# A change to a kernel

A Trainium2 kernel in raw Bass. Each change is traced through the code before it is run; then its result is given, and at the end why.

## The inputs

From the reference program:

~~~python
D_MODEL = 1024
BATCH = 1
SEQ = 512
DEPTH = 2
DEC_BATCH = 8
DEC_SEQ = 1
PAST_LEN = 1024
PAGE_SIZE = 128
HEAD_DIM = 64
D_MIX = D_MODEL
SB_HEADS = D_MIX // (4 * HEAD_DIM)
RET_HEADS = D_MIX // (4 * HEAD_DIM)
NSA_HEADS = D_MIX // (2 * HEAD_DIM)
NSA_KV = NSA_HEADS // 4
NSA_REP = NSA_HEADS // NSA_KV
D_SB = SB_HEADS * HEAD_DIM
D_RET = RET_HEADS * HEAD_DIM
D_NSA = NSA_HEADS * HEAD_DIM
D_NSA_KV = NSA_KV * HEAD_DIM
D_FF = 4 * D_MODEL
ROPE_THETA = 500000.0
ROT_DIM = HEAD_DIM // 4
RET_THETA = 10000.0
RET_CHUNK = 128
Q_BLOCK = 128
BLK_CMP = 32
BLK_SEL = 64
TOP_N = 16
WINDOW = 512
FORCE_SCORE = 1.0e4
NEG = -1.0e30
EPS = 1e-6
kernel_name = 'hymba_style_sb_retention_nsa_decoder_step'
~~~

The reference program's inputs, by name, type and shape:

~~~text
x_prompt: float32 [1, 512, 1024]
x_sample: float32 [8, 1, 1024]
cache_sb_k: float32 [2, 80, 128, 4, 64]
cache_sb_v: float32 [2, 80, 128, 4, 64]
cache_cmp_k: float32 [2, 80, 128, 2, 64]
cache_cmp_v: float32 [2, 80, 128, 2, 64]
cache_slc_k: float32 [2, 80, 128, 2, 64]
cache_slc_v: float32 [2, 80, 128, 2, 64]
state_win_k: float32 [2, 8, 512, 2, 64]
state_win_v: float32 [2, 8, 512, 2, 64]
state_ret: float32 [2, 8, 4, 64, 64]
page_table: int32 [8, 8]
norm1_g: float32 [2, 1024]
w_in: float32 [2, 1024, 3096]
nsa_q_norm: float32 [2, 64]
nsa_k_norm: float32 [2, 3, 64]
cmp_pos_k: float32 [2, 32, 64]
cmp_pos_v: float32 [2, 32, 64]
cmp_w_k: float32 [2, 64, 64]
cmp_w_v: float32 [2, 64, 64]
w_out: float32 [2, 1024, 1024]
norm2_g: float32 [2, 1024]
w_up: float32 [2, 1024, 4096]
w_down: float32 [2, 4096, 1024]
~~~

## The kernel

This version passes the check below. Parts that the changes do not touch are left out, as marked.

~~~python
import math
from contextlib import ExitStack
import numpy as np
import concourse.bass as bass
from concourse import mybir
F32 = mybir.dt.float32
BF16 = mybir.dt.bfloat16
I32 = mybir.dt.int32
ALU = mybir.AluOpType
ACT = mybir.ActivationFunctionType
AXX = mybir.AxisListType.X
P = 128
D = 1024
KD = D // P
SEQ, NB, DEPTH = 512, 8, 2
PAST, PAGE, NPAGE = 1024, 128, 8
HD = 64
TILES = SEQ // P + 1
TOK = SEQ + NB
# ... lines 20 to 24 left out
SB_Q, SB_K, SB_V = 0, 256, 512
R_Q, R_K, R_V, R_G = 768, 1024, 1280, 1536
N_Q, C_K, C_V, S_K, S_V, W_K, W_V, N_G = 1792, 2304, 2432, 2560, 2688, 2816, 2944, 3072
T_SBQ, T_SBK, T_RQ, T_RK, T_NQ, T_SK, T_WK = 0, 2, 4, 6, 8, 12, 13
PACK = {0: 0, 1: 512, 3: 896, 2: 1024}
PACKED = 1280
IT_WIN, IT_KW, IT_K, IT_VW, IT_V, IT_WO, IT_UP, IT_DN, N_ITEMS = 0, 6, 7, 15, 16, 24, 26, 34, 42
# ... lines 32 to 97 left out
class Decoder:
    def __init__(self, nc, ctx, ins, outs, consts):
        self.nc, self.ctx, self.ins, self.outs, self.consts = nc, ctx, ins, outs, consts
        sb = self.sb
        self.x_res = sb("x_res", [P, TILES, D])
        self.xt = sb("xt", [P, KD * TOK])
        self.big = sb("big", [P, (FF // P) * TOK])
        self.tt = sb("tt", [P, 14, TOK])
        self.ring = sb("ring", [P, SLOTS, SLOT])
        self.cst = sb("cst", [P, N_KEEP])
        self.ident_b = sb("ident_b", [P, P], BF16)
        self.sb_neg_b = sb("sb_neg_b", [P, P], BF16)
# ... lines 110 to 117 left out
        self.phi_k = sb("phi_k", [P, P])
        self.phi_v = sb("phi_v", [P, P])
# ... lines 120 to 129 left out
        self.scr = sb("scr", [P, 3200])
# ... lines 131 to 133 left out
        self.ps = ctx.enter_context(nc.psum_tensor("ps", [P, 8, 512], F32))
        self.psf = self.ps[:].rearrange("p b n -> p (b n)")
        self.proj = self.big[:, 0:TILES * N_IN].rearrange("p (t n) -> p t n", n=N_IN)
# ... lines 137 to 140 left out
        self.slot_ready = [self.sem(f"slot{s}_ready") for s in range(SLOTS)]
        self.gathered = [[self.sem(f"slot{s}_{kind}_gathered") for kind in ("sb", "slc", "cmp")]
# ... lines 143 to 146 left out
        self.ret_state_in = self.sem("ret_state_in")
        self.n_out = 0
# ... lines 149 to 152 left out
    def sem(self, name):
        s = self.ctx.enter_context(self.nc.semaphore(name))
        self.layer_sems.append(s)
        return s
    def c(self, name):
        s, w = CONST_AT[name]
        return self.cst[:, s:s + w]
# ... lines 160 to 171 left out
    def slot(self, i):
        return self.ring[:, i % SLOTS, :]
# ... lines 174 to 210 left out
    def gather(self, pool, i):
        for s, v in self.freed[i - SLOTS]:
            pool.wait_ge(s, v)
        kv = "k" if i < IT_VW else "v"
        b = i - (IT_K if kv == "k" else IT_V)
        for kind, (cache, off, w) in enumerate((("sb", 0, 256), ("slc", 2048, 128), ("cmp", 3072, 128))):
            src = self.ins[f"cache_{cache}_{kv}"].rearrange("l n (s i) h d -> (l n s) (i h d)", s=16)
            pool.indirect_dma_start(out=self.slot(i)[:, off:off + 8 * w], out_offset=None, in_=src,
                                    in_offset=bass.IndirectOffsetOnAxis(ap=self.row_i[:, b:b + 1], axis=0)
                                    ).then_inc(self.gathered[i % SLOTS][kind], 16)
    def program(self):
        nc = self.nc
        self.n_pool = self.ins["cache_sb_k"].shape[1]
        self.setup()
        with nc.Fori(0, DEPTH) as l:
# ... lines 226 to 233 stand in the diff
            self.mlp_up()
            self.mlp_down()
            nc.gpsimd.dma_reset()
# ... lines 237 to 247 left out
            def _(sp):
                sp.dma_start(self.cst[:], self.consts[:, 0:N_KEEP]).then_inc(loaded, 16)
                sp.dma_start(stage, self.consts[:, N_KEEP:N_CONST]).then_inc(loaded, 16)
                with nc.allow_non_contiguous_dma("page table"):
                    for j in range(NPAGE):
                        sp.dma_start(self.pages[16 * j:16 * (j + 1), :],
                                     a["page_table"].rearrange("b j -> j b")[j].partition_broadcast(16)
                                     ).then_inc(loaded, 16)
                sp.dma_start(self.x_res[:, 0:4, :], a["x_prompt"][0].rearrange("(t p) n -> p t n", p=P)
                             ).then_inc(loaded, 16)
                sp.dma_start(self.x_res[0:NB, 4, :], a["x_sample"].rearrange("b s n -> (b s) n")).then_inc(loaded, 16)
                sp.wait_ge(loaded, 192)
# ... lines 260 to 283 left out
            def _(sp):
                sp.dma_start(o["y_prompt"][0].rearrange("(t p) n -> p t n", p=P), self.x_res[:, 0:4, :]
                             ).then_inc(stored, 16)
                sp.dma_start(o["y_sample"].rearrange("b s n -> (b s) n"), self.x_res[0:NB, 4, :]).then_inc(stored, 16)
                sp.wait_ge(stored, 32)
    def linker(self, eng, name):
        chain, n = self.sem(name), [0]
        def link(instr):
            n[0] += 1
            instr.then_inc(chain, 1)
            eng.wait_ge(chain, n[0])
        return link
# ... lines 296 to 300 left out
    def norm(self, name, gain, first=False):
        nc, l = self.nc, self.l
        x, ss = self.x_res, self.stat[:, 0:5]
        r, tmp = self.small[:, 8:13], self.small[:, 16:21]
        xn = self.scr[:, 0:2 * D].rearrange("p (i n) -> p i n", i=2)
        squares, var_ready, root = (self.sem(name + s) for s in ("_squares", "_var", "_root"))
        scaled, turned, copied = (self.sem(name + s) for s in ("_scaled", "_turned", "_copied"))
        with nc.Block() as block:
# ... lines 309 to 341 left out
            def _(act):
# ... lines 343 to 350 left out
                act.activation(r, ss, ACT.Ln).then_inc(root, 1)
# ... lines 352 to 381 left out
            def _(pe):
                ident = self.c("ident")
                for t in range(TILES):
                    n = rows(t)
                    pe.wait_ge(scaled, t + 1)
                    if t >= 2:
                        pe.wait_ge(copied, t - 1)
                    for k in range(KD):
                        ins = pe.transpose(self.ps[:, 2 * (t % 2) + k // 4, (k % 4) * P:(k % 4) * P + n],
                                           xn[0:n, t % 2, k * P:(k + 1) * P], ident[0:n, 0:n])
                    ins.then_inc(turned, 1)
# ... lines 393 to 401 left out
    def project(self):
        nc, l, pj = self.nc, self.l, self.proj
# ... lines 404 to 416 left out
        sq = self.spare[:, 0:896].rearrange("p (h d) -> p h d", d=HD)
# ... lines 418 to 424 left out
        with nc.Block() as block:
            @block.sync
            def _(sp):
                self.issue_until(sp, l, IT_KW + SLOTS)
# ... lines 429 to 469 left out
            def _(act):
                v = 0
                def copy_turned(t, dst, nblk, scaled):
# ... lines 473 to 476 left out
                    if scaled:
                        ins = act.activation(self.tt[:, dst:dst + scaled, cols(t)], src[:, 0:scaled, :], ACT.Copy,
                                             scale=HD ** -0.5)
# ... lines 480 to 484 left out
                for i, c in enumerate(CHUNKS):
# ... lines 486 to 500 left out
                    if c == 6:
# ... lines 502 to 508 left out
                        act.activation(rs, ms, ACT.Ln).then_inc(root, 1)
                        act.wait_ge(root, 1)
                        act.activation(rs, rs, ACT.Exp, scale=-0.5).then_inc(root, 1)
# ... lines 512 to 520 left out
            def _(dve):
# ... lines 522 to 535 left out
                dve.tensor_scalar(ms, ms, 1.0 / HD, EPS, ALU.mult, ALU.add).then_inc(var_ready, 1)
# ... lines 537 to 585 left out
    def store_heads(self, sp):
        o, l, pj = self.outs, self.l, self.proj
        lay = bass.ds(l, 1)
        for name, c0, w in (("sb_k", SB_K, 256), ("sb_v", SB_V, 256), ("cmp_k", C_K, P), ("cmp_v", C_V, P),
                            ("slc_k", S_K, P), ("slc_v", S_V, P), ("win_k", W_K, P), ("win_v", W_V, P)):
            dst = o["p_" + name][lay].rearrange("o b (t p) h d -> p (o b t) (h d)", p=P)
            sp.dma_start(dst, pj[:, 0:4, c0:c0 + w]).then_inc(self.outputs_done, 16)
            if name.startswith("win"):
                dst = o["s_" + name][lay, :, WIN - 1:WIN].rearrange("o b w h d -> (o b w) (h d)")
# ... lines 595 to 691 stand in the diff
        st_mm, st_ready, var_ready, root = (self.sem(s) for s in ("ret_state_mm", "ret_state", "ret_var", "ret_root"))
# ... lines 693 to 712 stand in the diff
        s_g = nc.dram_tensor("scratch_gates", [NB, 24], F32, kind="Internal").ap()
        self.s_q = nc.dram_tensor("scratch_sb_q", [NB, 256], F32, kind="Internal").ap()
        kw = self.spare[:, 0:1024].rearrange("p (i n) -> p i n", i=8)
        pl = self.spare[:, 1024:1056]
        self.kcmp_t = self.scr[:, 2912:2928]
        self.vcmp = self.scr[0:16, 3072:3200]
# ... lines 719 to 750 stand in the diff
                ins.then_inc(st_mm, 1)
                pe.wait_ge(built, 1)
                pe.wait_ge(st_new, 1)
                for b in range(NB):
                    for x in range(2):
                        ins = pe.matmul(self.ps[0:32, 4, 0:HD], self.q_wide[:, x * 256 + b * 32:x * 256 + b * 32 + 32],
                                        st[:, b, x, :], start=(b == 0 and x == 0), stop=(b == NB - 1 and x == 1))
# ... lines 758 to 781 stand in the diff
                act.activation(s_r, s_r, ACT.Exp, scale=-0.5).then_inc(s_root, 1)
            @block.vector
            def _(dve):
                link = self.linker(dve, "ret_dve_chain")
                for i in range(8):
                    kv, t = divmod(i, 4)
                    src = pj[:, t, (C_K, C_V)[kv]:(C_K, C_V)[kv] + P].rearrange("p (g d) -> p g d", g=2)
# ... lines 789 to 815 stand in the diff
                link(dve.tensor_copy(xc, sq.rearrange("p (t h) d -> p t h d", t=4)))
                link(dve.tensor_tensor(sq, sq, sq, ALU.mult))
# ... lines 818 to 827 stand in the diff
                self.refine_rsqrt(dve, link, r, var, tmp)
                link(dve.tensor_tensor(xc, xc, r.rearrange("p (t h) -> p t h", t=4).unsqueeze(3).broadcast_to(
                    [P, 4, 4, HD]), ALU.mult))
# ... lines 831 to 838 stand in the diff
                link(dve.tensor_reduce(s_mu, ov, AXX, ALU.add))
                link(dve.tensor_scalar(s_mu, s_mu, 1.0 / HD, None, ALU.mult))
                link(dve.tensor_tensor(ov, ov, s_mu.unsqueeze(2).broadcast_to([NB, 4, HD]), ALU.subtract))
                link(dve.tensor_tensor(s_sq, orow, orow, ALU.mult))
                link(dve.tensor_reduce(s_var, sv, AXX, ALU.add))
                dve.tensor_scalar(s_var, s_var, 1.0 / HD, EPS, ALU.mult, ALU.add).then_inc(s_var_ready, 1)
                dve.wait_ge(s_root, 2)
                self.refine_rsqrt(dve, link, s_r, s_var, s_tmp)
                link(dve.tensor_tensor(ov, ov, s_r.unsqueeze(2).broadcast_to([NB, 4, HD]), ALU.mult))
                link(dve.tensor_tensor(pj[0:NB, 4, R_Q:R_Q + 256], orow, pj[0:NB, 4, R_G:R_G + 256], ALU.mult))
            @block.sync
            def _(sp):
                src = a["state_ret"][lay].rearrange("o b (x h) d e -> (h d) (o b) x e", h=2)
                for x in range(2):
                    sp.dma_start(st[:, :, x, :], src[:, :, x, :]).then_inc(self.ret_state_in, 16)
# ... lines 854 to 859 stand in the diff
                    sp.dma_start(v_rows[h * HD:(h + 1) * HD].rearrange("p (y e) -> p y e", e=HD),
                                 src.partition_broadcast(HD)).then_inc(v_read, 16)
                with nc.allow_non_contiguous_dma("sample gates"):
                    sp.dma_start(self.gate_rows[:], s_g.rearrange("b (h c) -> (b h) c", c=3)).then_inc(v_read, 16)
                sp.wait_ge(v_read, 48)
                sp.wait_ge(st_new, 1)
                dst = o["s_ret"][lay].rearrange("o b (x h) d e -> (h d) (o b) x e", h=2)
                for x in range(2):
                    sp.dma_start(dst[:, :, x, :], st[:, :, x, :]).then_inc(self.outputs_done, 16)
                sp.wait_ge(o_copied, 1)
                sp.dma_start(s_o, osb).then_inc(o_stored, 16)
                sp.wait_ge(o_stored, 16)
                sp.dma_start(orow, s_o.rearrange("(b h) d -> b (h d)", b=NB)).then_inc(o_read, 16)
                sp.wait_ge(st_ready, 1)
                dst = o["p_ret"][lay].rearrange("o b h d e -> d (o b h) e")
                sp.dma_start(dst, state.rearrange("p (h e) -> p h e", h=4)).then_inc(self.outputs_done, 16)
                self.n_out += 48
                sp.wait_ge(o_read, 16)
                sp.wait_ge(self.outputs_done, self.n_out)
            @block.gpsimd
            def _(pool):
                pool.memset(self.q_wide[:], 0.0).then_inc(cleared, 1)
                pool.wait_ge(cleared, 1)
                for g in range(2):
                    p = slice(g * HD, (g + 1) * HD)
                    pool.tensor_copy(self.q_nsa[p, :, 4 * g:4 * g + 4],
                                     self.tt[p, T_NQ:T_NQ + 4, SEQ:TOK].rearrange("p r b -> p b r"))
                    for x in range(2):
                        dst = self.q_wide[p, x * 256:x * 256 + 288].rearrange("p (b y) -> p b y", y=36)[:, :, 2 * x + g]
                        ins = pool.tensor_copy(dst, self.tt[p, T_RQ + x, SEQ:TOK])
                ins.then_inc(built, 1)
    def sparse_attention(self):
        nc, l = self.nc, self.l
        prompt, sample = self.prompt_sparse(), self.sample_cached()
        def in_turn(eng, name):
            a, b = prompt[name](eng), sample[name](eng)
            live = [a, b]
# ... lines 897 to 900 left out
        with nc.Block() as block:
            @block.sync
            def _(sp):
                sp.dma_start(self.q_everywhere, self.s_q.rearrange("b n -> (b n)").partition_broadcast(P)
                             ).then_inc(self.q_spread, 16)
                self.issue_until(sp, l, IT_WO + SLOTS)
            @block.tensor
            def _(pe):
                in_turn(pe, "pe")
            @block.scalar
            def _(act):
                in_turn(act, "act")
            @block.vector
            def _(dve):
                in_turn(dve, "dve")
            @block.gpsimd
            def _(pool):
                for _ in sample["pool"](pool):
                    pass
    def prompt_sparse(self):
        pj = self.proj
        qk_done, nmax_ready, exp_done, turned = (self.sem(s) for s in ("ns_qk", "ns_negmax", "ns_exp", "ns_turned"))
        copied = [self.sem("ns_copied_dve"), self.sem("ns_copied_act")]
        pv_done, o_read = self.sem("ns_pv"), self.sem("ns_o_read")
# ... lines 925 to 935 left out
        def pe_steps(pe):
            for u in range(U + 2):
                if u < U:
# ... lines 939 to 941 left out
                    if br == 0:
                        mask = self.cmp_neg_b[:, qt * 16:qt * 16 + 16]
                        keys = self.kcmp_t[g * HD:(g + 1) * HD, :]
                    else:
                        mask = self.nsa_neg_b[:]
# ... lines 947 to 949 left out
                    pe.matmul(s[:, nk - mask.shape[1]:nk], self.ident_b[:], mask, start=True, stop=True,
                              skip_group_check=True)
                    pe.matmul(s[:, 0:nk], self.tt[g * HD:(g + 1) * HD, T_NQ + r, qt * P:(qt + 1) * P], keys,
                              start=False, stop=True, skip_group_check=True).then_inc(qk_done, 1)
# ... lines 954 to 964 left out
                if u >= 2:
# ... lines 966 to 975 left out
                    else:
                        v0 = (S_V, W_V)[br - 1] + g * HD
# ... lines 978 to 980 left out
                    ins.then_inc(pv_done, 1)
                yield
        def copy_probs(eng, w):
            qt, br, _ = units[w]
            eng.wait_ge(turned, w + 1)
            if w >= 2:
                eng.wait_ge(pv_done, w - 1)
            k, n = (16, P) if br == 0 else (P, (qt + 1) * P)
            dst, src = pt[w % 2][0:k, 0:n], self.ps[0:k, 2, 0:n]
            if w % 2 == 0:
                eng.tensor_copy(dst, src).then_inc(copied[0], 1)
            else:
                eng.activation(dst, src, ACT.Copy).then_inc(copied[1], 1)
# ... lines 994 to 1008 left out
        def dve_steps(dve):
            link = self.linker(dve, "ns_dve_chain")
            for u in range(U + 2):
# ... lines 1012 to 1020 left out
                if u >= 2 and (u - 2) % 8 == 7:
# ... lines 1022 to 1031 left out
                    acc = pj[:, qt, N_Q:N_Q + 512].rearrange("p (r g d) -> p g r d", r=4, g=2)
# ... lines 1033 to 1044 left out
    def sample_cached(self):
        l, pj, ident = self.l, self.proj, self.c("ident")
        sem = self.sem
        turned, scored, pooled = sem("sk_turned"), sem("sk_scored"), sem("sk_pooled")
        copied = [sem("sk_copied_dve"), sem("sk_copied_act")]
# ... lines 1050 to 1055 left out
        slc_read, z_ready, cum_added = sem("sx_slc_read"), sem("sx_z"), sem("sx_cum_added")
# ... lines 1057 to 1070 left out
        scr = self.scr
        kt = [scr[:, 0:512], scr[:, 512:1024]]
        kw = scr[:, 1024:2048]
        kw_sum = scr[:, 2048:2176]
        plk, kct = scr[:, 2048:2304], scr[:, 2304:2560]
        R = NB * 8
# ... lines 1077 to 1081 left out
        masked = scr[0:R, 2048:2304]
# ... lines 1083 to 1091 left out
        unused = self.tt[:, 0:8, :].rearrange("p j t -> p (j t)")
# ... lines 1093 to 1116 left out
        def pe_steps(pe):
# ... lines 1118 to 1206 left out
            for step in range(2 * NB + 2):
# ... lines 1208 to 1219 left out
                if b < NB:
                    self.wait_item(pe, IT_V + b, (0, 1))
                    w = self.slot(IT_V + b)
                    for i in range(4 * part, 4 * part + 4):
                        pe.matmul(out_sb(b, 4), w_sb[:, i * 32 + b * 4:i * 32 + b * 4 + 4],
                                  w[:, i * 256:(i + 1) * 256], start=False, stop=False, skip_group_check=True)
                        ins = pe.matmul(out_nsa(b, 8), pt_slc[:, i * 64 + b * 8:i * 64 + b * 8 + 8],
                                        w[:, 2048 + i * P:2048 + (i + 1) * P], start=False, stop=False,
                                        skip_group_check=True)
# ... lines 1229 to 1260 left out
        def dve_steps(dve):
# ... lines 1262 to 1318 left out
            dve.tensor_reduce(imp, pcmp.rearrange("p (n c) -> p n c", c=2), AXX, ALU.add).then_inc(c_norm, 1)
# ... lines 1320 to 1343 left out
            dve.tensor_tensor(z, z, cum, ALU.add).then_inc(cum_added, 1)
# ... lines 1345 to 1391 left out
        def act_steps(act):
# ... lines 1393 to 1398 left out
            act.wait_ge(z_ready, 1)
            act.activation(esb, z, ACT.Abs).then_inc(abs_r, 1)
            act.wait_ge(abs_r, 1)
            act.activation(esb, esb, ACT.Exp, scale=-1.0).then_inc(e_r, 1)
            yield
            act.wait_ge(e_r, 1)
            act.activation(esb, esb, ACT.Ln, bias=1.0).then_inc(ln_r, 1)
            act.wait_ge(cmax, 1)
            act.activation(pcmp, pcmp, ACT.Exp, bias=sm(1), accum_out=sm(5)).then_inc(cexp, 1)
            yield
            act.wait_ge(w_max, 1)
            act.activation(pwin, pwin, ACT.Exp, bias=sm(3), accum_out=sm(11)).then_inc(w_exp, 1)
            yield
            act.wait_ge(s_max, 1)
            act.activation(pslc, pslc, ACT.Exp, bias=sm(9), accum_out=sm(14)).then_inc(s_exp, 1)
            yield
            act.wait_ge(cum_added, 1)
            act.activation(w_sb, z, ACT.Exp).then_inc(w_r, 1)
# ... lines 1417 to 1420 left out
            for step in range(2 * NB + 2):
                b, part = divmod(step, 2)
                if b in (3, 7) and part == 1:
                    act.wait_ge(v_pooled, b + 1)
                    act.activation(plv[b // 4], self.ps[:, 6, b // 4 * P:(b // 4 + 1) * P], ACT.Copy
                                   ).then_inc(v_pool_copied, 1)
                if b in (4, 8) and part == 0:
                    act.wait_ge(v_mapped, b // 4)
# ... lines 1429 to 1434 stand in the diff
                ins = pool.tensor_copy(q_slc[:, b, 8 * b:8 * b + 8], self.q_nsa[:, b, :])
            ins.then_inc(q_built, 1)
            for b in range(NB):
                self.wait_item(pool, IT_K + b, (0,))
# ... lines 1439 to 1467 left out
    def output_projection(self):
        nc, l, pj = self.nc, self.l, self.proj
# ... lines 1470 to 1474 left out
        with nc.Block() as block:
            @block.sync
            def _(sp):
                self.issue_until(sp, l, IT_UP + SLOTS)
                sp.wait_ge(self.shift_done, 32)
# ... lines 1480 to 1508 left out
            def _(pool):
                src = self.o_sample.rearrange("p (x j b) -> p j x b", x=2, j=6)
                for blocks, part in ((slice(0, 2), src[:, 0:2]), (slice(4, 8), src[:, 2:6])):
                    ins = pool.tensor_copy(self.xtv[:, blocks, SEQ:TOK].rearrange("p j (x b) -> p j x b", x=2), part)
                ins.then_inc(s_placed, 1)
            @block.scalar
            def _(act):
                for t in range(4):
                    act.wait_ge(turned, t + 1)
                    for j in range(2):
                        act.activation(self.xtv[:, 4 * j:4 * j + 4, cols(t)],
                                       self.ps[:, 2 * (t % 2) + j, :].rearrange("p (k n) -> p k n", k=4), ACT.Copy
                                       ).then_inc(t_copied, 1)
                act.wait_ge(turned, 5)
                act.activation(self.xtv[:, 2:4, SEQ:TOK],
                               self.ps[:, 0, 0:256].rearrange("p (k n) -> p k n", k=2)[:, :, 0:NB], ACT.Copy
                               ).then_inc(t_copied, 1)
            @block.vector
            def _(dve):
                for n in range(2):
                    for t in range(TILES):
                        u, m = n * TILES + t, rows(t)
                        dve.wait_ge(mm_done, u + 1)
                        x = self.x_res[0:m, t, n * 512:(n + 1) * 512]
                        dve.tensor_tensor(x, x, self.ps[0:m, 4 + u % 4, :], ALU.add).then_inc(added, 1)
# ... lines 1534 to 1542 left out
            def _(sp):
                self.issue_until(sp, l, IT_DN + SLOTS)
# ... lines 1545 to 1560 left out
            def _(act):
                for u in range(FF // P):
                    act.wait_ge(mm_done, u + 1)
                    if u >= 2:
                        act.wait_ge(sq_done, u - 1)
                    act.activation(rbuf[u % 2].rearrange("p (x n) -> p x n", x=2),
                                   self.ps[:, 2 * (u % 4):2 * (u % 4) + 2, 0:H], ACT.Relu).then_inc(relu_done, 1)
            @block.vector
            def _(dve):
                for u in range(FF // P):
                    dve.wait_ge(relu_done, u + 1)
                    dve.tensor_tensor(self.hid[:, u, :], rbuf[u % 2], rbuf[u % 2], ALU.mult).then_inc(sq_done, 1)
    def mlp_down(self):
        nc, l = self.nc, self.l
        part, f_done, copied, turned, added = (self.sem(s) for s in ("dn_part", "dn_features", "dn_copied",
# ... lines 1576 to 1579 left out
        with nc.Block() as block:
            @block.sync
            def _(sp):
                self.issue_until(sp, l, N_ITEMS)
            @block.tensor
            def _(pe):
                for n in range(2):
                    for q in range(4):
# ... lines 1588 to 1590 left out
                        for f in range(4):
                            if n == 1 and q == 0:
                                pe.wait_ge(added, f + 1)
                            for half in range(2):
                                for k in range(8):
                                    ins = pe.matmul(self.ps[:, 2 * f + half, 0:H], w[:, k, f * P:(f + 1) * P],
                                                    self.hid[:, q * 8 + k, half * H:(half + 1) * H],
                                                    start=(q == 0 and k == 0), stop=(q == 3 and k == 7),
                                                    skip_group_check=True)
# ... lines 1600 to 1609 left out
            def _(act):
                for n in range(2):
                    for f in range(4):
                        if f < 3:
                            act.wait_ge(f_done, 3 * n + f + 1)
                        else:
                            act.wait_ge(part, 4 * (n + 1))
                        act.activation(self.xtv[:, 4 * n + f, :].rearrange("p (x n) -> p x n", x=2),
                                       self.ps[:, 2 * f:2 * f + 2, 0:H], ACT.Copy).then_inc(copied, 1)
            @block.vector
            def _(dve):
                for u in range(8):
                    f = u % 4
                    dve.wait_ge(turned, u + 1)
                    x = self.x_res[:, 0:4, u * P:(u + 1) * P]
                    dve.tensor_tensor(x, x, self.ps[:, 2 * f, :].rearrange("p (t n) -> p t n", t=4), ALU.add)
                    x = self.x_res[0:NB, 4, u * P:(u + 1) * P]
                    dve.tensor_tensor(x, x, self.ps[0:NB, 2 * f + 1, 0:P], ALU.add).then_inc(added, 1)
# ... lines 1628 to 1638 left out
def kernel(**inputs):
# ... lines 1640 to 1644 left out
    arrays, ins, outs = {}, {}, {}
# ... lines 1646 to 1648 left out
        ins[name] = nc.dram_tensor(f"in_{name}", a.shape, _mybir.dt.from_np(a.dtype), kind="ExternalInput").ap()
# ... lines 1650 to 1652 left out
    for name, shape in _OUTS:
        outs[name] = nc.dram_tensor(f"out_{name}", shape, F32, kind="ExternalOutput").ap()
# ... lines 1655 to 1657 left out
~~~

## The check

Each version is built for the chip and then run in the instruction-level simulator with its race detector on. The run must end, and the outputs must be finite and agree with the reference within bounds. A version can fail by a data race, a semaphore race, a deadlock, NaN or inf, wrong values, a read of memory that it has not written, or a refusal by the build. The simulator fills memory that was never written with NaN and refuses most reads of bytes that still belong to an earlier tile. The race detector takes semaphore waits and drains, with what follows from them, as order. Queue order serves between TensorE's matmuls and transposes, except in the row-tile case below; on another engine it does not order a compute instruction's write after an earlier compute instruction's read, whatever the distance. It also counts as data races, when nothing orders them, two engines on one PSUM bank and 32-partition quadrant, reads included; two matmuls from different row tiles of one tiling mode into one bank and quadrant; and two Pool instructions in which different Q7 cores both read or both write the same 16 partitions, the cores being counted from each operand's start partition. A wait on an engine's compute instruction covers its earlier compute instructions. Most reads of SBUF or PSUM bytes last written under another tensor's name are refused, padding included.

## Change 1, to the kernel above

~~~diff
--- before.py
+++ after.py
@@ -226,8 +226,7 @@
             self.l = l
             self.norm("n1", self.g1, first=True)
             self.project()
-            self.stick_breaking()
-            self.retention()
+            self.stick_breaking_and_retention()
             self.sparse_attention()
             self.output_projection()
             self.norm("n2", self.g2)
@@ -595,97 +594,7 @@
             else:
                 dst = o["s_" + name][lay].rearrange("o b s h d -> (o b s) (h d)")
             sp.dma_start(dst, pj[0:NB, 4, c0:c0 + w]).then_inc(self.outputs_done, 16)
-    def stick_breaking(self):
-        nc, pj = self.nc, self.proj
-        z_ready, abs_ready, ln_ready, l_ready = (self.sem(s) for s in ("sb_z", "sb_abs", "sb_ln", "sb_softplus"))
-        e_ready, cum_ready, w_ready, pv_done = (self.sem(s) for s in ("sb_e", "sb_cum", "sb_w", "sb_pv"))
-        lbuf = [self.xt[:, 0:PACKED], self.xt[:, PACKED:2 * PACKED]]
-        wbuf = self.xt[:, 2 * PACKED:3 * PACKED]
-        ebuf = [self.scr[:, 0:PACKED], self.scr[:, PACKED:2 * PACKED]]
-        zb = lambda h: self.psf[:, (h % 2) * 1536:(h % 2) * 1536 + PACKED]
-        with nc.Block() as block:
-            @block.tensor
-            def _(pe):
-                for i in range(5):
-                    if i < 4:
-                        h, p0 = i, (i % 2) * HD
-                        if h >= 2:
-                            pe.wait_ge(w_ready, h - 1)
-                        for jb in (0, 1, 3, 2):
-                            n = SEQ - jb * P
-                            ins = pe.matmul(zb(h)[:, PACK[jb]:PACK[jb] + n],
-                                            self.tt[p0:p0 + HD, T_SBK + h // 2, jb * P:(jb + 1) * P],
-                                            self.tt[p0:p0 + HD, T_SBQ + h // 2, jb * P:SEQ],
-                                            start=(jb != 3), stop=True, skip_group_check=True)
-                        ins.then_inc(z_ready, 1)
-                    if i >= 1:
-                        h = i - 1
-                        pe.wait_ge(l_ready, h + 1)
-                        for jb in range(4):
-                            a = PACK[jb]
-                            pe.matmul(zb(h)[:, a:a + P], self.ident_b[:], self.sb_neg_b[:], start=False, stop=True,
-                                      skip_group_check=True)
-                            ins = pe.matmul(zb(h)[:, a:a + SEQ - jb * P], self.c("neg_suffix"),
-                                            lbuf[h % 2][:, a:a + SEQ - jb * P], start=False, stop=True,
-                                            skip_group_check=True)
-                            for j2 in range(jb + 1, 4):
-                                n2 = SEQ - j2 * P
-                                ins = pe.matmul(zb(h)[:, a + (j2 - jb) * P:a + SEQ - jb * P], self.c("neg_ones"),
-                                                lbuf[h % 2][:, PACK[j2]:PACK[j2] + n2], start=False, stop=True,
-                                                skip_group_check=True)
-                        ins.then_inc(cum_ready, 1)
-                        pe.wait_ge(w_ready, h + 1)
-                        for qb in range(4):
-                            for jb in range(qb + 1):
-                                a = PACK[jb] + (qb - jb) * P
-                                ins = pe.matmul(self.psf[:, 3072 + qb * 256 + h * HD:3072 + qb * 256 + (h + 1) * HD],
-                                                wbuf[:, a:a + P], pj[:, jb, SB_V + h * HD:SB_V + (h + 1) * HD],
-                                                start=(jb == 0), stop=(jb == qb), skip_group_check=True)
-                        ins.then_inc(pv_done, 1)
-            @block.vector
-            def _(dve):
-                link = self.linker(dve, "sb_dve_chain")
-                for h in range(4):
-                    dve.wait_ge(ln_ready, h + 1)
-                    if h >= 2:
-                        dve.wait_ge(cum_ready, h - 1)
-                    link(dve.scalar_tensor_tensor(out=lbuf[h % 2], in0=zb(h), scalar=0.0, in1=ebuf[h % 2],
-                                                  op0=ALU.max, op1=ALU.add))
-                    for jb in range(4):
-                        d = lbuf[h % 2][:, PACK[jb]:PACK[jb] + P]
-                        ins = dve.tensor_tensor(d, d, self.c("sb_mask"), ALU.mult)
-                    ins.then_inc(l_ready, 1)
-            @block.scalar
-            def _(act):
-                def softplus_tail(h):
-                    act.wait_ge(z_ready, h + 1)
-                    if h >= 2:
-                        act.wait_ge(l_ready, h - 1)
-                    act.activation(ebuf[h % 2], zb(h), ACT.Abs).then_inc(abs_ready, 1)
-                    act.wait_ge(abs_ready, h + 1)
-                    act.activation(ebuf[h % 2], ebuf[h % 2], ACT.Exp, scale=-1.0).then_inc(e_ready, 1)
-                    act.wait_ge(e_ready, h + 1)
-                    act.activation(ebuf[h % 2], ebuf[h % 2], ACT.Ln, bias=1.0).then_inc(ln_ready, 1)
-                softplus_tail(0)
-                for h in range(4):
-                    if h < 3:
-                        softplus_tail(h + 1)
-                    act.wait_ge(cum_ready, h + 1)
-                    if h >= 1:
-                        act.wait_ge(pv_done, h)
-                    act.activation(wbuf, zb(h), ACT.Exp).then_inc(w_ready, 1)
-                act.wait_ge(pv_done, 4)
-                act.activation(pj[:, 0:4, SB_Q:SB_Q + 256],
-                               self.psf[:, 3072:4096].rearrange("p (q n) -> p q n", q=4), ACT.Copy)
-            @block.sync
-            def _(sp):
-                self.store_heads(sp)
-                self.n_out = 16 * 16
-            @block.gpsimd
-            def _(pool):
-                self.gather(pool, IT_K)
-                self.gather(pool, IT_K + 1)
-    def retention(self):
+    def stick_breaking_and_retention(self):
         nc, pj, o, a = self.nc, self.proj, self.outs, self.ins
         lay = bass.ds(self.l, 1)
         s_ready, copied, masked, pv_done = (self.sem(s) for s in ("ret_inner", "ret_copied", "ret_masked", "ret_pv"))
@@ -693,20 +602,25 @@
         cleared, built, v_stored, v_read, st_new, o_mm, o_copied, o_stored, o_read, s_var_ready, s_root = (
             self.sem(s) for s in ("rs_cleared", "rs_queries", "rs_v_stored", "rs_v_read", "rs_state", "rs_mm",
                                   "rs_copied", "rs_o_stored", "rs_o_read", "rs_var", "rs_root"))
+        z_ready, abs_ready, ln_ready, l_ready = (self.sem(s) for s in ("sb_z", "sb_abs", "sb_ln", "sb_softplus"))
+        e_ready, cum_ready, w_ready, sb_done = (self.sem(s) for s in ("sb_e", "sb_cum", "sb_w", "sb_pv"))
+        sb_o_read, o_taken = self.sem("sb_out_read"), self.sem("ret_out_read")
         weighted, pooled, p_copied, mapped = (self.sem(s) for s in ("cp_weighted", "cp_pooled", "cp_copied",
                                                                     "cp_mapped"))
-        ibuf = [self.xt[:, 0:PACKED], self.xt[:, PACKED:2 * PACKED]]
-        sq = self.xt[:, 2560:3584].rearrange("p (h d) -> p h d", d=HD)
-        state = self.scr[0:HD, 0:256]
+        slot = self.slot(IT_K + 1)
+        lbuf, wbuf, ibuf = (self.xt[:, i * PACKED:(i + 1) * PACKED] for i in range(3))
+        ebuf = self.scr[:, 0:PACKED]
+        sb_z, ret_z = self.psf[:, 0:PACKED], self.psf[:, 1536:1536 + PACKED]
+        out_of = lambda bank, h, qb: self.ps[:, bank, (h % 2) * 256 + qb * HD:(h % 2) * 256 + (qb + 1) * HD]
+        sq = slot[:, 2048:3072].rearrange("p (h d) -> p h d", d=HD)
+        state = slot[0:HD, 3648:3904]
         mu, var, r, tmp = (self.small[:, 16 * i:16 * i + 16] for i in range(4))
-        zb = lambda h: self.psf[:, (h % 2) * 1536:(h % 2) * 1536 + PACKED]
-        unused = self.tt[:, 0:4, :].rearrange("p j t -> p (j t)")
-        st = unused[:, 0:1024].rearrange("p (b x e) -> p b x e", b=NB, x=2)
-        v_rows = unused[:, 1024:2048]
+        st = slot[:, 0:1024].rearrange("p (b x e) -> p b x e", b=NB, x=2)
+        v_rows = slot[:, 1024:2048]
         vb = v_rows.rearrange("p (b x e) -> p b x e", b=NB, x=2)
-        osb = self.scr[0:32, 256:320]
-        orow = self.scr[0:NB, 384:640]
-        s_sq = self.scr[0:NB, 640:896]
+        osb = slot[0:32, 3584:3648]
+        orow = slot[0:NB, 3072:3328]
+        s_sq = slot[0:NB, 3328:3584]
         s_mu, s_var, s_r, s_tmp = (self.small[0:NB, 64 + 4 * i:68 + 4 * i] for i in range(4))
         s_v = nc.dram_tensor("scratch_ret_v", [NB, 256], F32, kind="Internal").ap()
         s_o = nc.dram_tensor("scratch_ret_o", [32, HD], F32, kind="Internal").ap()
@@ -719,32 +633,56 @@
         with nc.Block() as block:
             @block.tensor
             def _(pe):
-                for i in range(5):
-                    if i < 4:
-                        h, p0 = i, (i % 2) * HD
-                        if h >= 2:
-                            pe.wait_ge(copied, h - 1)
-                        for jb in (0, 1, 3, 2):
-                            n = SEQ - jb * P
-                            ins = pe.matmul(zb(h)[:, PACK[jb]:PACK[jb] + n],
-                                            self.tt[p0:p0 + HD, T_RK + h // 2, jb * P:(jb + 1) * P],
-                                            self.tt[p0:p0 + HD, T_RQ + h // 2, jb * P:SEQ],
-                                            start=(jb != 3), stop=True, skip_group_check=True)
-                        ins.then_inc(s_ready, 1)
-                    if i >= 1:
-                        h = i - 1
-                        pe.wait_ge(masked, h + 1)
-                        for qb in range(4):
-                            for jb in range(qb + 1):
-                                a0 = PACK[jb] + (qb - jb) * P
-                                ins = pe.matmul(self.psf[:, 3072 + qb * 256 + h * HD:3072 + qb * 256 + (h + 1) * HD],
-                                                ibuf[h % 2][:, a0:a0 + P], pj[:, jb, R_V + h * HD:R_V + (h + 1) * HD],
-                                                start=(jb == 0), stop=(jb == qb), skip_group_check=True)
-                        ins.then_inc(pv_done, 1)
+                def scores(z, t_k, t_q, h):
+                    p0 = (h % 2) * HD
+                    for jb in (0, 1, 3, 2):
+                        n = SEQ - jb * P
+                        ins = pe.matmul(z[:, PACK[jb]:PACK[jb] + n],
+                                        self.tt[p0:p0 + HD, t_k + h // 2, jb * P:(jb + 1) * P],
+                                        self.tt[p0:p0 + HD, t_q + h // 2, jb * P:SEQ],
+                                        start=(jb != 3), stop=True, skip_group_check=True)
+                    return ins
+                def products(bank, weights, v0, h):
+                    for qb in range(4):
+                        for jb in range(qb + 1):
+                            a0 = PACK[jb] + (qb - jb) * P
+                            ins = pe.matmul(out_of(bank, h, qb), weights[:, a0:a0 + P],
+                                            pj[:, jb, v0 + h * HD:v0 + (h + 1) * HD],
+                                            start=(jb == 0), stop=(jb == qb), skip_group_check=True)
+                    return ins
+                def sb_products(h):
+                    if h >= 1:
+                        pe.wait_ge(sb_o_read, h)
+                    products(6, wbuf, SB_V, h).then_inc(sb_done, 1)
+                for h in range(4):
+                    if h >= 1:
+                        pe.wait_ge(w_ready, h)
+                    scores(sb_z, T_SBK, T_SBQ, h).then_inc(z_ready, 1)
+                    if h >= 1:
+                        pe.wait_ge(copied, h)
+                    scores(ret_z, T_RK, T_RQ, h).then_inc(s_ready, 1)
+                    if h >= 1:
+                        sb_products(h - 1)
+                    pe.wait_ge(masked, h + 1)
+                    if h >= 1:
+                        pe.wait_ge(o_taken, h)
+                    products(7, ibuf, R_V, h).then_inc(pv_done, 1)
+                    pe.wait_ge(l_ready, h + 1)
+                    for jb in range(4):
+                        a0 = PACK[jb]
+                        pe.matmul(sb_z[:, a0:a0 + P], self.ident_b[:], self.sb_neg_b[:], start=False, stop=True,
+                                  skip_group_check=True)
+                        ins = pe.matmul(sb_z[:, a0:a0 + SEQ - jb * P], self.c("neg_suffix"),
+                                        lbuf[:, a0:a0 + SEQ - jb * P], start=False, stop=True, skip_group_check=True)
+                        for j2 in range(jb + 1, 4):
+                            ins = pe.matmul(sb_z[:, a0 + (j2 - jb) * P:a0 + SEQ - jb * P], self.c("neg_ones"),
+                                            lbuf[:, PACK[j2]:PACK[j2] + SEQ - j2 * P], start=False, stop=True,
+                                            skip_group_check=True)
+                    ins.then_inc(cum_ready, 1)
                 pe.wait_ge(copied, 4)
                 for h in range(4):
                     for t in range(4):
-                        ins = pe.matmul(self.ps[0:HD, 0, h * HD:(h + 1) * HD],
+                        ins = pe.matmul(self.ps[0:HD, 3, h * HD:(h + 1) * HD],
                                         pj[:, t, R_K + h * HD:R_K + (h + 1) * HD],
                                         pj[:, t, R_V + h * HD:R_V + (h + 1) * HD], start=(t == 0), stop=(t == 3),
                                         skip_group_check=True)
@@ -758,24 +696,44 @@
                 ins.then_inc(o_mm, 1)
                 pe.wait_ge(weighted, 1)
                 for i in range(8):
-                    ins = pe.matmul(self.ps[:, 1, 4 * i:4 * i + 4], kw[:, i, :], self.c("blk_ind"), start=True,
+                    ins = pe.matmul(self.ps[:, 5, 4 * i:4 * i + 4], kw[:, i, :], self.c("blk_ind"), start=True,
                                     stop=True, skip_group_check=True)
                 ins.then_inc(pooled, 1)
+                pe.wait_ge(w_ready, 4)
+                sb_products(3)
                 pe.wait_ge(p_copied, 1)
-                pe.matmul(self.ps[:, 2, 0:16], self.phi_k[:], pl[:, 0:16], start=True, stop=True)
-                pe.matmul(self.ps[0:16, 3, 0:P], pl[:, 16:32], self.phi_v[:], start=True, stop=True
+                pe.matmul(self.ps[:, 0, 0:16], self.phi_k[:], pl[:, 0:16], start=True, stop=True)
+                pe.matmul(self.ps[0:16, 1, 0:P], pl[:, 16:32], self.phi_v[:], start=True, stop=True
                           ).then_inc(mapped, 1)
             @block.scalar
             def _(act):
+                def take_sb_output(h):
+                    act.wait_ge(sb_done, h + 1)
+                    act.activation(pj[:, 0:4, SB_Q + h * HD:SB_Q + (h + 1) * HD],
+                                   self.ps[:, 6, (h % 2) * 256:(h % 2 + 1) * 256].rearrange("p (q d) -> p q d", q=4),
+                                   ACT.Copy).then_inc(sb_o_read, 1)
                 for h in range(4):
+                    act.wait_ge(z_ready, h + 1)
+                    if h >= 1:
+                        act.wait_ge(l_ready, h)
+                    act.activation(ebuf, sb_z, ACT.Abs).then_inc(abs_ready, 1)
+                    act.wait_ge(abs_ready, h + 1)
+                    act.activation(ebuf, ebuf, ACT.Exp, scale=-1.0).then_inc(e_ready, 1)
+                    act.wait_ge(e_ready, h + 1)
+                    act.activation(ebuf, ebuf, ACT.Ln, bias=1.0).then_inc(ln_ready, 1)
                     act.wait_ge(s_ready, h + 1)
-                    if h >= 2:
-                        act.wait_ge(pv_done, h - 1)
-                    act.activation(ibuf[h % 2], zb(h), ACT.Copy).then_inc(copied, 1)
+                    if h >= 1:
+                        act.wait_ge(pv_done, h)
+                    act.activation(ibuf, ret_z, ACT.Copy).then_inc(copied, 1)
+                    if h >= 1:
+                        take_sb_output(h - 1)
+                    act.wait_ge(cum_ready, h + 1)
+                    act.activation(wbuf, sb_z, ACT.Exp).then_inc(w_ready, 1)
                 act.wait_ge(var_ready, 1)
                 act.activation(r, var, ACT.Ln).then_inc(root, 1)
                 act.wait_ge(root, 1)
                 act.activation(r, r, ACT.Exp, scale=-0.5).then_inc(root, 1)
+                take_sb_output(3)
                 act.wait_ge(s_var_ready, 1)
                 act.activation(s_r, s_var, ACT.Ln).then_inc(s_root, 1)
                 act.wait_ge(s_root, 1)
@@ -789,27 +747,42 @@
                     pos = (self.pos_k, self.pos_v)[kv][:].unsqueeze(1).broadcast_to([P, 2, HD])
                     ins = dve.tensor_tensor(kw[:, i, :].rearrange("p (g d) -> p g d", g=2), src, pos, ALU.mult)
                 ins.then_inc(weighted, 1)
+                def sample_states():
+                    dve.wait_ge(v_read, 48)
+                    kt = self.tt[:, T_RK:T_RK + 2, SEQ:TOK].rearrange("p x b -> p b x").unsqueeze(3).broadcast_to(
+                        [P, NB, 2, HD])
+                    link(dve.tensor_tensor(vb, vb, kt, ALU.mult))
+                    dve.wait_ge(self.ret_state_in, 32)
+                    for x in range(2):
+                        ins = dve.scalar_tensor_tensor(out=st[:, :, x, :], in0=st[:, :, x, :],
+                                                       scalar=self.c("gam_one")[:, x:x + 1], in1=vb[:, :, x, :],
+                                                       op0=ALU.mult, op1=ALU.add)
+                    ins.then_inc(st_new, 1)
+                def blocks_masked(buf, mask):
+                    for jb in range(4):
+                        d = buf[:, PACK[jb]:PACK[jb] + P]
+                        ins = dve.tensor_tensor(d, d, self.c(mask), ALU.mult)
+                    return ins
                 for h in range(4):
+                    dve.wait_ge(ln_ready, h + 1)
+                    if h >= 1:
+                        dve.wait_ge(cum_ready, h)
+                    link(dve.scalar_tensor_tensor(out=lbuf, in0=sb_z, scalar=0.0, in1=ebuf, op0=ALU.max,
+                                                  op1=ALU.add))
+                    blocks_masked(lbuf, "sb_mask").then_inc(l_ready, 1)
                     dve.wait_ge(copied, h + 1)
-                    for jb in range(4):
-                        d = ibuf[h % 2][:, PACK[jb]:PACK[jb] + P]
-                        ins = dve.tensor_tensor(d, d, self.c("ret_mask"), ALU.mult)
-                    ins.then_inc(masked, 1)
-                dve.wait_ge(v_read, 48)
-                kt = self.tt[:, T_RK:T_RK + 2, SEQ:TOK].rearrange("p x b -> p b x").unsqueeze(3).broadcast_to(
-                    [P, NB, 2, HD])
-                link(dve.tensor_tensor(vb, vb, kt, ALU.mult))
-                dve.wait_ge(self.ret_state_in, 32)
-                for x in range(2):
-                    ins = dve.scalar_tensor_tensor(out=st[:, :, x, :], in0=st[:, :, x, :],
-                                                   scalar=self.c("gam_one")[:, x:x + 1], in1=vb[:, :, x, :],
-                                                   op0=ALU.mult, op1=ALU.add)
-                ins.then_inc(st_new, 1)
-                dve.wait_ge(pv_done, 4)
-                acc = self.psf[:, 3072:4096].rearrange("p (h d) -> p h d", d=HD)
-                link(dve.tensor_reduce(mu, acc, AXX, ALU.add))
+                    blocks_masked(ibuf, "ret_mask").then_inc(masked, 1)
+                    if h == 1:
+                        sample_states()
+                    dve.wait_ge(pv_done, h + 1)
+                    link(dve.tensor_copy(
+                        sq.rearrange("p (t h) d -> p t h d", t=4)[:, :, h, :],
+                        self.ps[:, 7, (h % 2) * 256:(h % 2 + 1) * 256].rearrange("p (q d) -> p q d", q=4)))
+                    link(dve.tensor_reduce(mu.rearrange("p (t h) -> p t h", t=4)[:, :, h],
+                                           sq.rearrange("p (t h) d -> p t h d", t=4)[:, :, h, :], AXX, ALU.add))
+                    dve.tensor_scalar(tmp[:, 0:1], mu[:, h:h + 1], 1.0, None, ALU.mult).then_inc(o_taken, 1)
                 link(dve.tensor_scalar(mu, mu, 1.0 / HD, None, ALU.mult))
-                link(dve.tensor_tensor(sq, acc, mu.unsqueeze(2).broadcast_to([P, 16, HD]), ALU.subtract))
+                link(dve.tensor_tensor(sq, sq, mu.unsqueeze(2).broadcast_to([P, 16, HD]), ALU.subtract))
                 dve.wait_ge(o_mm, 1)
                 dve.tensor_copy(osb, self.ps[0:32, 4, 0:HD]).then_inc(o_copied, 1)
                 xc = pj[:, 0:4, R_Q:R_Q + 256].rearrange("p t (h d) -> p t h d", h=4)
@@ -818,10 +791,10 @@
                 link(dve.tensor_reduce(var, sq, AXX, ALU.add))
                 dve.tensor_scalar(var, var, 1.0 / HD, EPS, ALU.mult, ALU.add).then_inc(var_ready, 1)
                 dve.wait_ge(pooled, 1)
-                dve.tensor_copy(pl, self.ps[:, 1, 0:32]).then_inc(p_copied, 1)
+                dve.tensor_copy(pl, self.ps[:, 5, 0:32]).then_inc(p_copied, 1)
                 dve.wait_ge(st_mm, 1)
                 dve.tensor_tensor(state.rearrange("p (h e) -> p h e", h=4),
-                                  self.ps[0:HD, 0, 0:256].rearrange("p (h e) -> p h e", h=4),
+                                  self.ps[0:HD, 3, 0:256].rearrange("p (h e) -> p h e", h=4),
                                   self.c("gam_last")[0:HD].unsqueeze(2).broadcast_to([HD, 4, HD]), ALU.mult
                                   ).then_inc(st_ready, 1)
                 dve.wait_ge(root, 2)
@@ -831,8 +804,8 @@
                 link(dve.tensor_tensor(pj[:, 0:4, R_Q:R_Q + 256], pj[:, 0:4, R_Q:R_Q + 256],
                                        pj[:, 0:4, R_G:R_G + 256], ALU.mult))
                 dve.wait_ge(mapped, 1)
-                dve.tensor_copy(self.kcmp_t, self.ps[:, 2, 0:16])
-                dve.tensor_copy(self.vcmp, self.ps[0:16, 3, 0:P])
+                dve.tensor_copy(self.kcmp_t, self.ps[:, 0, 0:16])
+                dve.tensor_copy(self.vcmp, self.ps[0:16, 1, 0:P])
                 dve.wait_ge(o_read, 16)
                 ov = orow.rearrange("p (h d) -> p h d", h=4)
                 sv = s_sq.rearrange("p (h d) -> p h d", h=4)
@@ -854,6 +827,8 @@
                 sp.dma_start(s_v, pj[0:NB, 4, R_V:R_V + 256]).then_inc(v_stored, 16)
                 sp.dma_start(s_g, self.gates[0:NB, 4, :]).then_inc(v_stored, 16)
                 sp.dma_start(self.s_q, pj[0:NB, 4, SB_Q:SB_Q + 256]).then_inc(v_stored, 16)
+                self.store_heads(sp)
+                self.n_out = 16 * 16
                 sp.wait_ge(v_stored, 48)
                 for h in range(2):
                     src = s_v.rearrange("b (x h e) -> h (b x) e", x=2, h=2)[h]
@@ -878,6 +853,7 @@
                 sp.wait_ge(self.outputs_done, self.n_out)
             @block.gpsimd
             def _(pool):
+                self.gather(pool, IT_K)
                 pool.memset(self.q_wide[:], 0.0).then_inc(cleared, 1)
                 pool.wait_ge(cleared, 1)
                 for g in range(2):
@@ -1429,6 +1405,7 @@
                     act.activation(vc[b // 4 - 1], self.ps[:, 7, 0:P], ACT.Copy).then_inc(v_map_copied, 1)
                 yield
         def pool_steps(pool):
+            self.gather(pool, IT_K + 1)
             pool.memset(self.q_wide[:], 0.0).then_inc(q_cleared, 1)
             pool.wait_ge(q_cleared, 1)
             for b in range(NB):
~~~

### Trace

1. The hunks, in order.
- Program: two phases become one block, so the block boundary between them goes.
- `stick_breaking` is removed, with its waits `w_ready`, `l_ready`, `cum_ready`, `pv_done`, `z_ready`, `abs_ready`, `e_ready`, `ln_ready`.
- Buffers: single `lbuf`, `wbuf`, `ibuf` in `xt`, single `ebuf` in `scr[0:1280]`; `sb_z` is banks 0-2, `ret_z` banks 3-5; `st`, `v_rows`, `sq`, `orow`, `s_sq`, `osb`, `state` move into ring slot `IT_K + 1`; new semaphores `sb_o_read`, `o_taken`.
- PE loop: interleaved heads; products go to bank 6 (sb) and bank 7 (ret); the state matmul moves to bank 3.
- PE tail: pooling to bank 5, `sb_products(3)`, phi maps to banks 0 and 1.
- ACT: merged loop, `take_sb_output` copies bank 6 into `pj` SB_Q.
- DVE: merged loop, per-head copy of bank 7 into `sq`, per-head `mu`, a marker write to `tmp[:, 0:1]`.
- DVE tail: reads renumbered to banks 5, 3, 0, 1.
- SP: `store_heads` and `n_out = 256` move here.
- Pool: gather `IT_K` here, gather `IT_K + 1` moved to `sparse_attention`.

2. Space and layout. `xt` holds 8 × 520 = 4160 elements; three buffers take 3840. Slot ranges: 0-1024, 1024-2048, 2048-3072, 3072-3328, 3328-3584, 3584-3648, 3648-3904, all disjoint. `gather` writes up to 3072 + 1024 = 4096, so a slot holds them. `ret_z` runs from 1536 to 2816, inside banks 3-5.

3. Is slot `IT_K + 1` = item 8 free? The old code gathered into it in the block after `project`, behind `self.freed[8 - SLOTS]`. SP's `issue_until(IT_KW + SLOTS)` names items 8 and above only if SLOTS exceeds 2, and items 7-14 are gathered by Pool. SLOTS, `freed` and `issue_until` are left out. The new DMA into `st` follows the end of the `project` block. The moved gather stands in the next block, after SP has waited `outputs_done` at 256 + 48 for the stores from `st` and `state`. Same tensor name `ring` throughout.

4. Banks 0-2 (`sb_z`). Trip h: PE writes after `w_ready >= h`, the ACT Exp that read trip h-1. DVE's read of trip h-1 precedes `l_ready = h`, which PE waited on in trip h-1. ACT's Abs waits `z_ready >= h+1`; DVE's read waits `ln_ready >= h+1`, which covers the Abs. PE's cumulative matmuls wait `l_ready >= h+1`; ACT's final Exp waits `cum_ready >= h+1`. One engine at a time on these banks, h = 0 to 3.

5. Row tiles. `scores` has K = 64 at `p0` 0 or 64. Into banks 0-2, trips h-1 and h use different row tiles; `cum_ready = h` sits after scores h-1, ACT waits on it, and PE waits `w_ready >= h`. Into banks 3-5 the chain is `s_ready`, `copied >= h`. Both row-tile changes are behind semaphores.

6. Written-bits. Order jb 0 (bank 0, start), jb 1 (512-896, bank 1, start), jb 3 (896-1024, bank 1, no start, bits clear, overwrites), jb 2 (bank 2, start). All bits are then set and the cumulative matmuls add. Bank 6 and 7: each qb group finishes before the next `start`; the Trainium skill, PSUM — Partial Sum Buffer, states that a first matmul clears bits and keeps data, so finished groups survive. Starts in banks 3-7 leave banks 0-2 alone.

7. `ebuf`, `lbuf`, `ibuf`, `wbuf` single-buffered. Abs into `ebuf` at h waits `l_ready >= h`, after DVE's read; ACT's own Ln of h-1 precedes `ln_ready`, hence `l_ready`. `lbuf` rewrite waits `cum_ready >= h`. `ibuf` rewrite waits `pv_done >= h`, which follows `masked`. `wbuf` at trip h: PE's `sb_products(h-1)` reads it; ACT waits `sb_done >= h` in `take_sb_output(h-1)` before the Exp. PE reads `wbuf` of h-1 after `w_ready >= h` at the top of the trip.

8. Banks 6 and 7. Bank 6: products of head h wait `sb_o_read >= h`; ACT reads after `sb_done >= h+1`. Bank 7: `o_taken >= h` before PE, `pv_done >= h+1` before DVE; the copy is linked before the marker increments. The marker reads `mu[:, h]`, index t = 0, head h, written by the linked reduce just before. Markers rewrite `tmp[:, 0:1]` with link waits between them, each covering the earlier instruction.

9. Tail banks. Bank 3 and 4, 5: PE waits `copied >= 4`, ACT's last read of `ret_z`. Bank 4's single group has one start. Banks 0, 1: `w_ready >= 4` precedes the phi matmuls, and DVE reads after `mapped`. DVE reads banks 4, 5, 3 after `o_mm`, `pooled`, `st_mm`; no later PE write goes there. ACT on bank 6 meets no other engine but PE, and reads after `sb_done`.

10. Deadlock by hand. h = 0: PE z, s; ACT Abs-Exp-Ln, copy; DVE `l_ready`, `masked`; PE `pv_done`, `cum_ready`; ACT `w_ready = 1`; DVE `o_taken = 1`. h = 1 adds `sample_states`, needing `v_read >= 48` and `ret_state_in >= 32`, which SP issues without waiting on compute. h = 3: PE waits `sb_o_read >= 2`, given in ACT trip 2. Tail: PE `o_mm` needs `built`, `st_new`; `sb_products(3)` needs `sb_o_read >= 3` from ACT trip 3, then `p_copied` from DVE, which needs only `pooled`. ACT gives `root = 2` before `take_sb_output(3)`. No cycle appears.

11. Does the moved `store_heads` read bytes that compute overwrites? It reads SB_K, SB_V, C_*, S_*, W_* columns. ACT writes SB_Q of tiles 0-3; DVE writes R_Q. `s_q` reads SB_Q of tile 4, `s_v` R_V of tile 4. Disjoint. The count 16 DMAs × 16 = 256, plus 48, matches the final wait at 304.

12. DMA semaphores. `v_stored` waits the full 48; `v_read` 48; `outputs_done` only its total. The Trainium skill, DMA: Bandwidth & Descriptors, warns of partial waits on a shared semaphore; none is partial here. Gather `IT_K` increments `gathered` of another slot than item 8, provided SLOTS exceeds 1.

13. `sq` values. The view `(t h) d` matches the old layout qb × 256 + h × 64, and `mu` has the same index. `sq - mu` in place, then the copy to `xc`, all linked. Does `xc` (R_Q of `pj`) have a PE reader? PE reads R_K, R_V, SB_V and `tt`. `kw` and `pl` stay in `spare`; `kcmp_t` at 2912 clears `ebuf`. DVE's `st` update follows the linked `vb` multiply and `ret_state_in`. The first DVE write of `tmp` after the markers is in `refine_rsqrt`, whose lines are left out, behind several links.

14. Neighbours on DVE and Pool. `blocks_masked(lbuf)` follows a link; `blocks_masked(ibuf)` follows `copied`. The next trip's `lbuf` write follows `cum_ready`. `link(tensor_scalar(mu, mu))` writes `mu` directly after the h = 3 marker reads `mu[:, 3:4]`: is that write after read ordered? The marker carries `.then_inc(o_taken, 1)`, and no DVE wait on `o_taken` or link stands between the two; the last link wait covers only the reduce before the marker. The check states that queue order off TensorE does not order a write after an earlier read. In earlier trips the next reduce writes other columns and links intervene. At h = 3 column 3 is read, then overwritten, with nothing between.

15. Weighing. Banks, counts, layouts and waits close. The pair in step 14 is unordered on every schedule: the marker's read of `mu[:, 3:4]` and the scaling write of all `mu` on DVE. The forecast is a data race reported in the first layer, after the head loop.

Verdict before the run: it fails with a data race (chance of passing: 10 in 100).

### Result

The version failed with a data race.

~~~text
RaceCondition: Serialization hazard (Pool instruction with Q7 core 4 reading SBUF partitions 64-79 then Pool instruction with Q7 core 0 reading SBUF partitions 64-79): the earlier instruction completes at semaphore $106 >= 16 and engine Pool has only waited for $106 >= 0 when the current instruction issues; two Q7 cores both reading, or both writing, the same 16 SBUF partitions at the same time can corrupt data and hang the Pool engine (seen on trn2 hardware). Make the Pool engine wait for the earlier instruction's completion before it issues the current one.
Earlier instruction:
I-1877 :  PL DMACopy out=[dt.float32@ring_set+4096:[[12288, 128], [1, 2048]]] in=[dt.float32@in_cache_sb_k_set:[[2048, 2560], [1, 2048]], dt.uint32@row_i_set:[[8, 128], [1, 1]], R[Pool_last_index_1875]] queue=qPoolDynamic mode=Copy oob_is_err=True cce_op=AluOpType.bypass single_packet=False ant_dge_precooked=False  update:S[slot1_sb_gathered]+=16
Current instruction:
I-1889 :  PL TensorCopy out=[dt.float32@q_nsa_set+4100:[[64, 64], [8, 8], [1, 4]]] in=[dt.float32@tt_set+470592:[[7280, 64], [1, 8], [520, 4]]] 
~~~

## Trying a fix

The earlier instruction, I-1877, is the "sb" DMA of `self.gather(pool, IT_K)`: its core 4 reads partitions 64-79, part of `row_i`. The current one, I-1889, is the `q_nsa` copy at g = 1. Its operand starts at partition 64, so core 0 reads 64-79. Between them Pool waits only for `cleared`, never for $106 (`slot1_sb_gathered`) at 16. The change set this off by placing the gather before the copies; formerly a block boundary stood between. A repair needs a completion wait between the two. Gathering last, behind `built` >= 1, orders the copies first without waiting on the DMA. The moved gather of `IT_K + 1` precedes only full-partition operations with matching cores. Step 14's unordered pair is another missing wait and is mended too: `o_taken` >= 4 before `mu` is scaled.

~~~diff
--- before.py
+++ after.py
@@ -782,4 +782,5 @@
                                            sq.rearrange("p (t h) d -> p t h d", t=4)[:, :, h, :], AXX, ALU.add))
                     dve.tensor_scalar(tmp[:, 0:1], mu[:, h:h + 1], 1.0, None, ALU.mult).then_inc(o_taken, 1)
+                dve.wait_ge(o_taken, 4)
                 link(dve.tensor_scalar(mu, mu, 1.0 / HD, None, ALU.mult))
                 link(dve.tensor_tensor(sq, sq, mu.unsqueeze(2).broadcast_to([P, 16, HD]), ALU.subtract))
@@ -854,5 +855,4 @@
             @block.gpsimd
             def _(pool):
-                self.gather(pool, IT_K)
                 pool.memset(self.q_wide[:], 0.0).then_inc(cleared, 1)
                 pool.wait_ge(cleared, 1)
@@ -865,4 +865,6 @@
                         ins = pool.tensor_copy(dst, self.tt[p, T_RQ + x, SEQ:TOK])
                 ins.then_inc(built, 1)
+                pool.wait_ge(built, 1)
+                self.gather(pool, IT_K)
     def sparse_attention(self):
         nc, l = self.nc, self.l
~~~

The wait on `built` covers every earlier Pool copy, so the gather's cores start after them; the block boundary then parts it from the next phase. Both added waits name counts that their own engine has already issued, so neither can deadlock, and no semaphore total or buffer changes. The DVE wait closes the write after the marker's read. The remaining risk is a fault in the merged schedule that the first message hid, or one resting on left-out lines. Chance of passing: 82 in 100.

The patched version passed the check.

The pass confirms that the gather behind `built` clears the reported hazard; the patched version was not run on a chip. The patch cures it and keeps the merge, giving up any overlap of the `IT_K` gather with the clear and the query copies. No run tested the `o_taken` wait alone. "precedes only full-partition operations" was partly a guess: the Pool lines after `self.wait_item(pool, IT_K + b, (0,))` are left out.

## Why change 1 failed

The check gives the deciding rule: two Pool instructions in which different Q7 cores read the same 16 partitions need order, the cores being counted from each operand's start partition. The wait on `cleared` does not supply it here: it shows that the memset is done, not that the DMA issued before it has completed. Before the change the block boundary likely supplied that order. On the chip, the message says, such a pair can corrupt data and hang the Pool engine, as seen on trn2 hardware.

The trace in hindsight. The outcome was reached by a cause that the message does not name. Step 14 decided it, on DVE's read and rewrite of `mu[:, 3:4]`; although headed "Neighbours on DVE and Pool", it examined no Pool instruction after the moved gather. The patched version orders the `mu` pair as well, and no run shows whether the check would have reported it.

Step 15, "reported in the first layer, after the head loop", is false: the report names two Pool instructions, and Pool's block has no head loop. Its "Banks, counts, layouts and waits close" is false too, since a Pool wait was missing. Step 10, "needs only `pooled`", is false: DVE's `pl` copy also stands behind `pv_done >= 4` and `o_mm >= 1`.

Steps 3, 12 and 13 rested on left-out lines. The message settles the ring: 12288 / 4096 gives 3 slots, item 7 in slot 1, item 8 in slot 2.

To carry over. When two Pool instructions become neighbours in the queue, compare the start partitions of their SBUF operands, an indirect DMA's index column included. Where different cores both read or both write the same 16 partitions, look for a wait that shows the earlier instruction complete. For a DMA its own semaphore at the full count shows that, and before the change the block boundary likely did; for a Pool compute instruction a wait on a later Pool compute instruction serves too, as the one on `built` does for the copies before it.
